# A change to a kernel

A Trainium2 kernel in raw Bass. Each change is traced through the code before it is run; then its result is given, and at the end why.

## The inputs

From the reference program:

~~~python
D_MODEL = 1024
BATCH = 1
SEQ = 512
DEPTH = 2
CHUNK = 64
Q_BLOCK = 128
N_MIXERS = 2
FOX_HEADS = 16
FOX_HEAD_DIM = D_MODEL // FOX_HEADS
HGRN_EXPAND = 128
HGRN_HEADS = D_MODEL // HGRN_EXPAND
HGRN_HEAD_DIM = HGRN_EXPAND
D_FF = -(-8 * D_MODEL // (3 * 256)) * 256
N_FOX = (DEPTH + 1) // 2
N_HGRN = DEPTH // 2
EPS = 1e-6
NORM_EPS = 1e-6
SB_HEADS = 8
SB_HEAD_DIM = 64
SB_WIDTH = SB_HEADS * SB_HEAD_DIM
POOL_WINDOWS = (2, 4, 8, 16)
POOL_GROUPS = len(POOL_WINDOWS)
POOL_WIDTH = D_MODEL - SB_WIDTH
POOL_GROUP_DIM = POOL_WIDTH // POOL_GROUPS
EVEN_IN_WIDTH = 3 * SB_WIDTH + POOL_WIDTH
EVEN_MIX_WIDTH = SB_WIDTH + POOL_WIDTH
GLA_HEADS = 4
GLA_KEY_WIDTH = D_MODEL // 2
GLA_VALUE_WIDTH = D_MODEL
GLA_KEY_DIM = GLA_KEY_WIDTH // GLA_HEADS
GLA_VALUE_DIM = GLA_VALUE_WIDTH // GLA_HEADS
GLA_GATE_RANK = 16
GLA_TAU = 16.0
ODD_IN_WIDTH = 2 * GLA_KEY_WIDTH + 2 * GLA_VALUE_WIDTH + GLA_GATE_RANK
FFN_HIDDEN = 2816
CONV_WIDTH = 3
N_EVEN = (DEPTH + 1) // 2
def setup_inputs(seed=0):
    out = dict(first_inputs(seed))
    for name, value in second_inputs(seed + 1).items():
        if name != "x":
            out[name + "_2"] = value
    return out
def setup_inputs(seed=0):
    import zlib
    import numpy as np
    out = dict(_drawn_inputs(seed))
    spreads = {}
    factors = {'hgrn_gnorm': 4.157,
     'mix_norm_even_2': 6.95,
     'sb_q_gain_2': 8.0,
     'sb_k_gain_2': 8.0,
     'mix_norm_odd_2': 5.328,
     'gla_b_a_2': 32.794,
     'gla_o_gain_2': 24.482,
     'ffn_norm_2': 5.411,
     'ffn_conv_b_2': 8.0}
    for name, (base, spread) in spreads.items():
        noise = np.random.default_rng([zlib.crc32(name.encode()), seed]).standard_normal(out[name].shape)
        drawn = base * np.exp(spread * noise) if base else spread * noise
        out[name] = __import__('jax').numpy.asarray(drawn.astype(out[name].dtype))
    for name, factor in factors.items():
        out[name] = (out[name] * factor).astype(out[name].dtype)
    return out
~~~

## The kernel

This version passes the check below. Parts that the changes do not touch are left out, as marked.

~~~python
from contextlib import ExitStack, contextmanager
import concourse.bass as bass
import numpy as np
from concourse import mybir
F32 = mybir.dt.float32
F32R = mybir.dt.float32r
U32 = mybir.dt.uint32
ACT = mybir.ActivationFunctionType
ALU = mybir.AluOpType
AX_X = mybir.AxisListType.X
P = 128
T = 512
TT = T // P
D = 1024
DT = D // P
FF = 2816
FT = FF // P
# ... lines 18 to 21 left out
EPS = 1e-6
# ... lines 23 to 53 left out
COL, _at = {}, 0
for _name, _n in (
    ("gain", 8 * DT), ("mix_even", DT), ("ffn_norm0", DT), ("mix_odd", DT), ("ffn_norm1", DT),
    ("fox_b", 1), ("lb_table", 3 * DT), ("hgrn_norm", 1), ("sb_q", 1), ("sb_k", 1), ("pool_scale", 4),
    ("gla_b", 4), ("gla_norm", 2), ("onehot", FOX_HEADS), ("conv0", 4 * 2 * FT), ("conv1", 4 * 2 * FT),
):
    COL[_name] = _at
    _at += _n
N_COLS = _at
PRE_GAIN = [COL["gain"], COL["gain"] + 2 * DT, COL["gain"] + 4 * DT, COL["gain"] + 6 * DT,
            COL["mix_even"], COL["ffn_norm0"], COL["mix_odd"], COL["ffn_norm1"]]
POST_GAIN = [COL["gain"] + DT, COL["gain"] + 3 * DT, COL["gain"] + 5 * DT, COL["gain"] + 7 * DT]
# ... lines 66 to 68 left out
def build(nc, io, stop=8):
# ... lines 70 to 75 left out
    with ExitStack() as ctx:
# ... lines 77 to 86 left out
        def sem(name):
            name = SHARED.get(name, (name,))[0]
            if name not in sems:
                sems[name] = ctx.enter_context(nc.semaphore(name))
            return sems[name]
        CREDITED = ("fx_out", "fx_turned", "hg_rstd", "hg_st", "hg_on", "hg_qe", "hg_lv", "hg_ms", "hg_lvl", "hg_scs", "hg_acc",
                    "hg_o", "hg_ds", "hg_sts", "hg_outh", "hg_out")
        def wait(eng, name, value):
            if isinstance(value, int) and value < 1:
                return
            of, base = SHARED.get(name, (name, 0))
            eng.wait_ge(sem(name), value + base + (of in CREDITED))
# ... lines 99 to 113 left out
        cols = fixed("cols", [P, N_COLS])
        ident = fixed("ident", [P, P])
        ones = fixed("ones", [P, P])
# ... lines 117 to 138 left out
        ps = [ctx.enter_context(nc.psum_tensor(f"bank{i}", [P, T], F32)) for i in range(8)]
# ... lines 140 to 144 left out
        mix_hi = nc.alloc_sbuf_tensor_at("mix_hi", [P, DT, T], F32R, offset=mix_at)
        mix_lo = nc.alloc_sbuf_tensor_at("mix_lo", [P, DT, T], F32R, offset=mix_at + 4 * DT * T)
# ... lines 147 to 157 left out
        def convert_dve(dve, slot, u, size):
            dve.wait_ge(sem("hi_ready"), u + 1)
            nc.vector.tensor_tensor(w_lo[:, slot, 0:size], raw[:, slot % 2, 0:size],
                                    w_hi[:, slot, 0:size].bitcast(F32), ALU.subtract).then_inc(sem("split_ready"), 1)
# ... lines 162 to 202 left out
        def act_square(act, q, i, par, src):
            if not isinstance(i, int) or 9 * q + i > 0:
                act.wait_ge(sem("sq_added"), 9 * q + i)
            nc.scalar.activation(sq[:, par, :], src, ACT.Square).then_inc(sem("sq_ready"), 1)
# ... lines 207 to 214 left out
        def pe_sum(pe, q):
            pe.wait_ge(sem("sq_added"), 9 * q + 9)
            nc.tensor.matmul(ps[7][:], ones[:], sq_sum[:], start=True, stop=True).then_inc(sem("ms_ready"), 1)
        def act_rstd(act, q):
            act.wait_ge(sem("ms_ready"), q + 1)
            nc.scalar.activation(ln_ms[:], ps[7][:], ACT.Ln, bias=EPS, scale=1.0 / D).then_inc(sem("ln_ready"), 1)
            act.wait_ge(sem("ln_ready"), q + 1)
            nc.scalar.activation(rstd[:], ln_ms[:], ACT.Exp, scale=-0.5).then_inc(sem("rstd_ready"), 1)
        def norm_dve(dve, s):
            q = PRE_SUM[s]
            dve.wait_ge(sem("rstd_ready"), q + 1)
            for i in range(DT + 1):
                if i < DT:
# ... lines 228 to 230 left out
                    nc.vector.scalar_tensor_tensor(tmp[:, i % 2, :], h[:, i, :], cols[:, g:g + 1], rstd[:], ALU.mult,
                                                   ALU.mult).then_inc(sem("xn_ready"), 1)
                if i:
                    k = i - 1
                    dve.wait_ge(sem("xhi_ready"), DT * s + k + 1)
                    nc.vector.tensor_tensor(x_lo[:, k, :], tmp[:, k % 2, :], x_hi[:, k, :].bitcast(F32),
                                            ALU.subtract).then_inc(sem("x_ready"), 1)
# ... lines 238 to 277 left out
        def end_dve(dve, s):
            if s < 4:
# ... lines 280 to 282 left out
                for i in range(DT + 2):
                    if i < DT:
# ... lines 285 to 287 left out
                        nc.vector.scalar_tensor_tensor(post_t[:, i % 2, :], y[:, i, :], cols[:, g:g + 1], rstd[:],
                                                       ALU.mult, ALU.mult).then_inc(sem("post_ready"), 1)
# ... lines 290 to 319 left out
        def act_ffn(act, s):
            f = s // 2
            def up_body(j, u, last):
                for p in range(2):
# ... lines 324 to 330 left out
                    else:
                        m = FT * (f - 2) + ft
                        cb = COL[f"conv{f - 2}"]
                        act.wait_ge(sem("gated_ready"), n + 2)
                        for half, buf in enumerate((conv_a, conv_g)):
                            used(act, u + 2 * p + half)
                            idx = 2 * ft + half
                            nc.scalar.activation(buf[:], ps[2 * p + half][:], ACT.Identity,
                                                 bias=cols[:, bass.ds(cb + 6 * FT + idx, 1)],
                                                 scale=cols[:, bass.ds(cb + 4 * FT + idx, 1)]).then_inc(sem("tap_ready"), 1)
# ... lines 341 to 354 left out
        def dve_ffn(dve, s):
            f = s // 2
            def up_body(j, u, last):
                for p in range(2):
# ... lines 359 to 361 left out
                    if f >= 2:
                        m = FT * (f - 2) + ft
                        cb = COL[f"conv{f - 2}"]
                        for half, buf in enumerate((conv_a, conv_g)):
                            idx = 2 * ft + half
                            dve.wait_ge(sem("tap_ready"), 2 * m + half + 1)
                            nc.vector.scalar_tensor_tensor(buf[:, 1:T], ps[2 * p + half][:, 0:T - 1],
                                                           cols[:, bass.ds(cb + 2 * FT + idx, 1)], buf[:, 1:T],
                                                           ALU.mult, ALU.add).then_inc(sem("tap1_ready"), 1)
                            dve.wait_ge(sem("tap1_ready"), 2 * m + half + 1)
                            ins = nc.vector.scalar_tensor_tensor(buf[:, 2:T], ps[2 * p + half][:, 0:T - 2],
                                                                 cols[:, bass.ds(cb + idx, 1)], buf[:, 2:T],
                                                                 ALU.mult, ALU.add)
# ... lines 375 to 383 left out
                    nc.vector.tensor_tensor(gated[:, p, :], silu[:, p, :], second, ALU.mult).then_inc(sem("gated_ready"), 1)
                    dve.wait_ge(sem("ahi_ready"), n + 1)
                    nc.vector.tensor_tensor(a_lo[:, ft, :], gated[:, p, :], a_hi[:, ft, :].bitcast(F32),
                                            ALU.subtract).then_inc(sem("a_ready"), 1)
# ... lines 388 to 397 left out
        def pe_out(pe, s, name, ready):
            def body(j, u, last):
                for c in range(4):
                    bank_free(pe, s, 4 * j + c) if (s, j, c) > (0, 0, 1) else None
                    pe.wait_ge(sem("split_ready"), u + c + 1)
                    for k in range(DT):
                        ready(pe, k)
                        ins = mm3(ps[c % 2][:], [w[:, c, k * P:(k + 1) * P] for w in (w_hi, w_lo)],
                                  [mix_hi[:, k, :], mix_lo[:, k, :]], k == 0, k == DT - 1)
# ... lines 407 to 550 left out
        def act_fox(act):
# ... lines 552 to 555 left out
            b = cols[:, COL["fox_b"]:COL["fox_b"] + 1]
            nc.scalar.activation(g_abs, ps[4][:], ACT.Abs, bias=b).then_inc(sem("fx_ls"), 1)
            act.wait_ge(sem("fx_ls"), 1)
            nc.scalar.activation(g_exp, g_abs, ACT.Exp, scale=-1.0).then_inc(sem("fx_ls"), 1)
            act.wait_ge(sem("fx_ls"), 2)
            nc.scalar.activation(g_abs, g_exp, ACT.Ln, bias=1.0).then_inc(sem("fx_ls"), 1)
            u0 = u_of("fox_qk")
            def exps(head, hd):
                for qt, maxed in ((3, 1), (2, 3), (0, 3), (1, 4)):
# ... lines 565 to 568 left out
                    nc.scalar.activation(prob[:, PROB_AT[qt]:PROB_AT[qt] + n], ps[S_BANK[qt]][:, S_AT[qt]:S_AT[qt] + n],
                                         ACT.Exp, bias=neg_max[:, hd, qt:qt + 1],
# ... lines 571 to 575 left out
            def output(head, hd, m):
                act.wait_ge(sem("fx_pv"), head + 1)
                r = ROWS[hd]
                nc.scalar.activation(mix_hi[r, m, :], ps[7][r, :], ACT.Copy).then_inc(sem("fx_outh"), 1)
            def step(p, par, do_proj, do_mix, last):
# ... lines 581 to 588 left out
                if do_proj:
# ... lines 590 to 592 left out
                    for hd in range(2):
                        nc.scalar.activation(q_hi[hd][ROWS[hd], :], ps[0][ROWS[hd], :], ACT.Copy,
                                             scale=0.125).then_inc(sem("fx_qh"), 1)
# ... lines 596 to 608 left out
        def dve_fox(dve):
# ... lines 610 to 614 left out
            nc.vector.tensor_tensor(gate_lo[:], gate_raw[:], gate_hi[:].bitcast(F32), ALU.subtract).then_inc(sem("fx_gate"), 2)
# ... lines 616 to 619 left out
            b = cols[:, COL["fox_b"]:COL["fox_b"] + 1]
# ... lines 621 to 624 left out
            nc.vector.tensor_tensor(log_f[:], c_sum[:], g_abs, ALU.subtract).then_inc(sem("fx_setup"), 1)
            dve.wait_ge(sem("fx_setup"), 2)
            nc.vector.tensor_tensor_scan(c_sum[:], fox_ones[:], log_f[:], 0.0, ALU.mult, ALU.add).then_inc(sem("fx_setup"), 1)
# ... lines 628 to 630 left out
            nc.vector.tensor_tensor(c_left[:], c_sum[:], c_head[:].bitcast(F32), ALU.subtract).then_inc(sem("fx_setup"), 1)
# ... lines 632 to 640 left out
            def forget(head):
                col = COL["onehot"] + head
                nc.vector.tensor_scalar(c_head[:], c_right[:].bitcast(F32), cols[:, bass.ds(col, 1)], None,
                                        ALU.mult).then_inc(sem("fx_c"), 1)
# ... lines 645 to 650 left out
            def normalise(head, hd):
# ... lines 652 to 654 left out
                for qt in range(TT):
                    sl = slice(PROB_AT[qt], PROB_AT[qt] + P * (qt + 1))
                    ins = nc.vector.tensor_scalar(prob[:, sl], prob[:, sl], rsums[:, hd, qt:qt + 1], None, ALU.mult)
                ins.then_inc(sem("fx_prob"), 1)
            def turned(head):
                for n_, (bank, at, n, to) in enumerate(PT_PARTS):
                    dve.wait_ge(sem("fx_pth"), 3 * head + n_ + 1)
                    ins = nc.vector.tensor_tensor(pt_lo[:, to:to + n], ps[bank][:, at:at + n],
                                                  pt_hi[:, to:to + n].bitcast(F32), ALU.subtract)
                ins.then_inc(sem("fx_pt"), 1)
            def output(head, hd, m):
                dve.wait_ge(sem("fx_outh"), head + 1)
                r = ROWS[hd]
                nc.vector.tensor_tensor(mix_lo[r, m, :], ps[7][r, :], mix_hi[r, m, :].bitcast(F32),
                                        ALU.subtract).then_inc(sem("fx_out"), 1)
            def step(p, par, do_proj, do_mix, last):
# ... lines 671 to 678 left out
                if do_proj:
                    for hd in range(2):
                        r = ROWS[hd]
                        dve.wait_ge(sem("fx_qh"), 2 * p + hd + 1)
                        nc.vector.scalar_tensor_tensor(q_lo[hd][r, :], ps[0][r, :], 0.125, q_hi[hd][r, :].bitcast(F32),
                                                       ALU.mult, ALU.subtract)
# ... lines 685 to 691 left out
                if do_proj:
                    dve.wait_ge(sem("fx_kh"), p + 1)
                    nc.vector.tensor_tensor(k_lo[:], ps[1][:], k_hi[:].bitcast(F32), ALU.subtract).then_inc(sem("fx_qk"), 1)
# ... lines 695 to 700 left out
        def pool_fox(pool):
            pool.wait_ge(sem("tokens_out"), 16)
            def stage(m, first):
# ... lines 704 to 707 left out
                nc.gpsimd.tensor_tensor(vs_lo[:], fv[:, m, :, :], vs_hi[:].bitcast(F32),
                                        ALU.subtract).then_inc(sem("fx_vs"), 1)
# ... lines 710 to 723 left out
        def stage(pool, v, vs, m, tag, used_name, used_per):
# ... lines 725 to 727 left out
            nc.gpsimd.tensor_tensor(vs[1][:], v[:, m, :, :], vs[0][:].bitcast(F32),
                                    ALU.subtract).then_inc(sem(tag + "_vs"), 1)
# ... lines 730 to 738 left out
        hgate = hg_g[:].rearrange("p (m t) -> p m t", m=8)
# ... lines 740 to 757 left out
        ho, hr = (hg.take(n, [P, T])[:] for n in ("ho", "hr"))
# ... lines 759 to 770 left out
            step(9, 1, False, False, True, True, True)
            step(10, 0, False, False, False, True, True)
        def less_middle(ve, out, l):
            if l == 3:
                v = lambda t: t.rearrange("p (g x) -> p g x", x=8)
                return ve.tensor_tensor(v(out), v(hb[:]), v(hb[:])[:, :, 3:4].to_broadcast([P, T // 8, 8]), ALU.subtract)
            b_, d_, half = halves(hb[:], l), halves(out, l), 32 >> l
            ref = b_[:, :, 0, half - 1:half].to_broadcast([P, T // (2 * half), half])
            ve.tensor_tensor(d_[:, :, 1, :], b_[:, :, 1, :], ref, ALU.subtract)
            return ve.tensor_tensor(d_[:, :, 0, :], ref, b_[:, :, 0, :], ALU.subtract)
        def pe_turn_kd(pe, bank, src):
            for tt in range(TT):
                ins = nc.tensor.transpose(ps[bank][:, tt * P:(tt + 1) * P], src[:, tt * P:(tt + 1) * P], ident[:])
            return ins
        def pe_hgrn(pe):
            pe_tokens(pe, 2, "hgrn_v", 16)
            pe.wait_ge(sem("tokens_out"), 32)
            pe_gates(pe, 2, "hgrn_g", 0)
            pe.wait_ge(sem("gates_out"), 8)
            u0 = u_of("hgrn_qf")
            def level(m, l):
                wait(pe, "hg_lvl", 4 * m + l + 1)
                wait(pe, "hg_acc", 4 * m + l - 1)
                key, query = (lx[0], lx[1]) if l == 3 else (lx[l % 2], lx[l % 2])
                for tt in range(TT):
                    sl = slice(tt * P, (tt + 1) * P)
# ... lines 797 to 803 stand in the diff
                if do_out:
# ... lines 805 to 815 stand in the diff
                if do_levels:
                    level(m, 0)
                    level(m, 1)
                    level(m, 2)
                if do_out:
                    wait(pe, "hg_scs", b + 1)
                    wait(pe, "hg_qes", b + 1)
                    wait(pe, "hg_sts", b + 1)
                    wait(pe, "hg_on", b)
                    for tt in range(TT):
                        mm3(ps[7][:, tt * P:(tt + 1) * P], [x[:, tt, :] for x in hvs], [x[:, tt * P:(tt + 1) * P] for x in scs],
                            True, False)
                        for c in (2 * tt, 2 * tt + 1):
                            if c:
                                sl = slice(c * CHUNK, (c + 1) * CHUNK)
                                ins = mm3(ps[7][:, sl], [x[:, c, :] for x in sts], [x[:, sl] for x in qe], False, c == 2 * tt + 1)
# ... lines 832 to 844 stand in the diff
        def act_hgrn(act):
            act.wait_ge(sem("hg_lb"), 1)
            nc.scalar.activation(lbt[:, 1:4, :], lbt[:, 1:4, :], ACT.Exp).then_inc(sem("hg_lbe"), 1)
            act_tokens(act, "hgrn_v", lambda cb, tt: hv[:, 2 * cb:2 * cb + 2, tt, :], 16)
# ... lines 849 to 855 stand in the diff
                c1 = lambda: ahead(convert_act, act, "hgrn_qf", 2 * par + 1, u0 + 2 * p + 1, last) if do_proj else None
                def kd_hi(half):
                    wait(act, "hg_kdt", b + 1)
                    wait(act, "hg_ds", b)
                    cp(kd[0][ROWS[half], half, :, :], ps[4][ROWS[half], :].rearrange("p (t c) -> p t c", t=TT), "hg_kdh")
                def level_hi(n, l, to, src):
                    wait(act, "hg_pr", 5 * m + n + 1)
                    wait(act, "hg_lv", 4 * m + l)
                    cp(to[0][:], src, "hg_prh")
                if do_levels:
                    used(act, u0 + 2 * m)
                    wait(act, "hg_qe", m)
                    cp(hq[:], ps[0][:], "hg_q")
# ... lines 869 to 874 stand in the diff
                    wait(act, "hg_sig", 3 * m + 1)
                    nc.scalar.activation(sg0, sg1, ACT.Ln, bias=1.0).then_inc(sem("hg_sig"), 1)
                if do_out:
                    kd_hi(1)
# ... lines 879 to 894 stand in the diff
                    cp(scs[0][:], sc[:], "hg_sch")
                c0()
                if do_levels:
                    wait(act, "hg_d0", m + 1)
                    ex(dl[0], dl[0], "hg_e")
                    wait(act, "hg_d", 4 * m + 1)
# ... lines 901 to 909 stand in the diff
                if do_out:
# ... lines 911 to 916 stand in the diff
                    ex(sg0, dl[1], "hg_e3", scale=-1.0)
                    wait(act, "hg_e3", m + 1)
                    ex(dl[1], dl[1], "hg_e")
                    level_hi(2, 1, lx[0], pr[0])
# ... lines 921 to 936 stand in the diff
                    cp(qe[0][:], pr[1], "hg_qeh")
            steps4(act, step)
            act_out(act, 2, "hgrn_out")
        def dve_hgrn(dve):
            lt = COL["lb_table"]
            row = lambda r: cols[:, lt + r * DT:lt + (r + 1) * DT]
            dve.wait_ge(sem("x_ready"), 8 * 2 + 8)
            n = [0]
            def link(ins, name="hg_setup"):
                n[0] += 1
                ins.then_inc(sem(name), 1)
                dve.wait_ge(sem(name), n[0])
            link(nc.vector.tensor_tensor(lbt[:, 0, :], row(0), row(1), ALU.max))
            link(nc.vector.tensor_tensor(lbt[:, 0, :], lbt[:, 0, :], row(2), ALU.max))
            for r in range(3):
                ins = nc.vector.tensor_tensor(lbt[:, 1 + r, :], row(r), lbt[:, 0, :], ALU.subtract)
            ins.then_inc(sem("hg_lb"), 1)
            for t in kd:
                nc.vector.memset(t[ROWS[1], 0, :, :].bitcast(F32), 0.0)
                nc.vector.memset(t[ROWS[0], 1, :, :].bitcast(F32), 0.0)
            link(nc.vector.memset(sc[:], 0.0))
            dve.wait_ge(sem("hg_lbe"), 1)
            link(nc.vector.tensor_tensor(lbt[:, 6, :], lbt[:, 1, :], lbt[:, 2, :], ALU.add))
            link(nc.vector.tensor_tensor(lbt[:, 4, :], lbt[:, 6, :], lbt[:, 3, :], ALU.add))
            link(nc.vector.reciprocal(lbt[:, 5, :], lbt[:, 4, :]))
            link(nc.vector.tensor_tensor(lbt[:, 6, :], lbt[:, 6, :], lbt[:, 5, :], ALU.mult))
            link(nc.vector.tensor_scalar(lbt[:, 7, :], lbt[:, 6, :], -1.0, 1.0, ALU.mult, ALU.add))
            dve_ahead_only(dve, "hgrn_v")
            dve_ahead_only(dve, "hgrn_g")
# ... lines 966 to 972 stand in the diff
                def take(head, l):
                    nc.vector.copy_predicated(sc[:].rearrange("p (t c) -> p t c", t=TT),
                                              lv_mask[:, l:l + 1, :].to_broadcast([P, TT, P]),
                                              ps[2 + l % 2][:].rearrange("p (t c) -> p t c", t=TT)).then_inc(sem("hg_acc"), 1)
                def product(l):
                    wait(dve, "hg_e", 4 * m + l + 1)
                    out, e_ = halves(pr[l % 2], l), halves(dl[l % 2], l)
                    nc.vector.tensor_tensor(out[:, :, 1, :], halves(hq[:], l)[:, :, 1, :], e_[:, :, 1, :], ALU.mult)
                    tt_(out[:, :, 0, :], halves(hk[:], l)[:, :, 0, :], e_[:, :, 0, :], ALU.mult, "hg_pr")
                def level_lo(n, to, src, name="hg_lvl"):
                    wait(dve, "hg_prh", 5 * m + n + 1)
                    ins = nc.vector.tensor_tensor(to[1][:], src, to[0][:].bitcast(F32), ALU.subtract)
                    ins.then_inc(sem(name), 1)
                def f_and_k():
                    wait(dve, "hg_sig", 3 * m + 3)
                    wait(dve, "hg_kd", m)
                    lb = [lbt[:, r, bass.ds(m, 1)] for r in (6, 7)]
                    nc.vector.tensor_scalar(dl[0], sg1, lb[1], lb[0], ALU.mult, ALU.add).then_inc(sem("hg_f"), 1)
                    wait(dve, "hg_f", m + 1)
                    nc.vector.tensor_scalar(hk[:], dl[0], -1.0, 1.0, ALU.mult, ALU.add).then_inc(sem("hg_k"), 1)
                if do_levels:
                    used(dve, u0 + 2 * m + 1)
                    wait(dve, "hg_pr", 5 * m)
                    nc.vector.tensor_scalar(sg0, ps[1][:], -80.0, None, ALU.max).then_inc(sem("hg_fl"), 1)
                if do_out:
                    wait(dve, "hg_lv", 4 * b + 4)
                    wait(dve, "hg_ds", b)
                    wait(dve, "hg_acc", 4 * b + 3)
                    for half in range(2):
                        wait(dve, "hg_kdh", 2 * b + half + 1)
                        r = ROWS[half]
                        ins = nc.vector.tensor_tensor(kd[1][r, half, :, :], ps[4][r, :].rearrange("p (t c) -> p t c", t=TT),
                                                      kd[0][r, half, :, :].bitcast(F32), ALU.subtract)
                        if half == 0:
                            take(b, 3)
                    ins.then_inc(sem("hg_kds"), 1)
                if do_levels:
                    f_and_k()
                if do_out:
                    wait(dve, "hg_qeh", b + 1)
                    wait(dve, "hg_o", b)
                    tt_(qe[1][:], pr[1], qe[0][:].bitcast(F32), ALU.subtract, "hg_qes")
                if do_levels:
                    wait(dve, "hg_lf", m + 1)
                    nc.vector.tensor_scalar(sg1, sg0, LOG_F_MIN, None, ALU.max).then_inc(sem("hg_lfc"), 1)
                    wait(dve, "hg_lfc", m + 1)
                    wait(dve, "hg_eb", m)
                    wait(dve, "hg_d", 4 * m)
                    nc.vector.tensor_tensor_scan(hb[:], scan_mask[:], sg1, 0.0, ALU.mult, ALU.add).then_inc(sem("hg_b"), 1)
# ... lines 1022 to 1038 stand in the diff
                    wait(dve, "hg_lv", 4 * m)
                    level_lo(0, lx[0], pr[0])
                if do_out:
                    wait(dve, "hg_sch", b + 1)
# ... lines 1043 to 1051 stand in the diff
                    wait(dve, "hg_sts", b)
                    for c in range(1, NCH):
                        ds_ = ps[5 + (c - 1) // 4][:, ((c - 1) % 4) * P:((c - 1) % 4 + 1) * P]
                        if c == 1:
                            nc.vector.tensor_copy(st[:, 1, :], ds_).then_inc(sem("hg_st"), 1)
                        else:
                            wait(dve, "hg_st", 7 * b + c - 1)
                            nc.vector.scalar_tensor_tensor(st[:, c, :], st[:, c - 1, :], dec[:, c - 1:c], ds_, ALU.mult,
                                                           ALU.add).then_inc(sem("hg_st"), 1)
                if do_levels:
                    wait(dve, "hg_lvl", 4 * m + 1)
                    product(2)
                c0()
# ... lines 1065 to 1070 stand in the diff
                    level_lo(2, lx[0], pr[0])
                    take(m, 0)
                    wait(dve, "hg_e", 4 * m + 4)
                    wait(dve, "hg_lvl", 4 * m + 2)
                    tt_(pr[1], hq[:], dl[1], ALU.mult, "hg_pr")
# ... lines 1076 to 1087 stand in the diff
                    v = lambda t: t.rearrange("p (g x) -> p g x", x=CHUNK)
                    wait(dve, "hg_ed", m + 1)
                    wait(dve, "hg_lvl", 4 * m + 4)
                    tt_(pr[0], hk[:], dl[0], ALU.mult, "hg_kd")
                    wait(dve, "hg_eb", m + 1)
                    wait(dve, "hg_lq", m + 1)
                    tt_(pr[1], hq[:], sg1, ALU.mult, "hg_qe")
                    take(m, 2)
                    wait(dve, "hg_st", 7 * m)
                    nc.vector.tensor_copy(dec[:], v(sg1)[:, :, CHUNK - 1]).then_inc(sem("hg_dec"), 1)
            steps4(dve, step)
            dve_out(dve, 2, "hgrn_out")
        def pool_hgrn(pool):
            pool.wait_ge(sem("x_ready"), 8 * 2 + 1)
            nc.gpsimd.dma_start(lv_mask[:], io["lv_mask"]).then_inc(sem("hg_consts"), 16)
            nc.gpsimd.dma_start(scan_mask[:], io["scan_mask"]).then_inc(sem("hg_consts"), 16)
            pool.wait_ge(sem("tokens_out"), 32)
            def head(m):
                wait(pool, "hg_b", m + 1)
                wait(pool, "hg_pr", 5 * m)
                less_middle(nc.gpsimd, dl[1], 1).then_inc(sem("hg_d"), 1)
                wait(pool, "hg_pr", 5 * m + 1)
                less_middle(nc.gpsimd, dl[0], 2).then_inc(sem("hg_d"), 1)
                wait(pool, "hg_pr", 5 * m + 2)
                less_middle(nc.gpsimd, dl[1], 3).then_inc(sem("hg_d"), 1)
                wait(pool, "hg_pr", 5 * m + 3)
                v = lambda t: t.rearrange("p (g x) -> p g x", x=CHUNK)
                last_b = v(hb[:])[:, :, CHUNK - 1:CHUNK].to_broadcast([P, NCH, CHUNK])
                nc.gpsimd.tensor_tensor(v(dl[0]), last_b, v(hb[:]), ALU.subtract).then_inc(sem("hg_d"), 1)
                stage(pool, hv, hvs, m, "hg", "hg_o", 1)
# ... lines 1118 to 1133 left out
        s_ones = sb.take("ones", [P, T])
# ... lines 1135 to 1202 left out
        def act_sb(act):
# ... lines 1204 to 1208 left out
            for i in range(4):
                wait(act, "sb_mixed", i + 1)
                c = COL["pool_scale"] + i
                nc.scalar.activation(B[i % 2], ps[4 + i][:], ACT.Copy, scale=cols[:, c:c + 1]).then_inc(sem("sb_pscaled"), 1)
                wait(act, "sb_pscaled", i + 1)
                wait(act, "sb_pool_out", i)
                nc.scalar.activation(mix_hi[:, 4 + i, :], B[i % 2], ACT.Copy).then_inc(sem("sb_phi"), 1)
            u0 = u_of("sb_qk")
            def rstd_of(bank, n, out):
                wait(act, "sb_ms", n)
                nc.scalar.activation(out, ps[bank][:], ACT.Ln, bias=EPS, scale=1.0 / SB_DIM).then_inc(sem("sb_ln"), 1)
                wait(act, "sb_ln", n)
                nc.scalar.activation(out, out, ACT.Exp, scale=-0.5).then_inc(sem("sb_rstd"), 1)
            def front(head):
# ... lines 1223 to 1230 left out
                nc.scalar.activation(s_prob[:], s_abs[:], ACT.Exp, scale=-1.0).then_inc(sem("sb_e"), 1)
                wait(act, "sb_e", head + 1)
                nc.scalar.activation(s_abs[:], s_prob[:], ACT.Ln, bias=1.0).then_inc(sem("sb_l"), 1)
# ... lines 1234 to 1241 left out
            def output(head, hd, m):
                wait(act, "sb_pv", head + 1)
                r = ROWS[hd]
                nc.scalar.activation(mix_hi[r, m, :], ps[7][r, :], ACT.Copy).then_inc(sem("sb_outh"), 1)
            def step(p, par, do_proj, do_mix, last):
# ... lines 1247 to 1254 left out
                if do_proj:
                    for n, (raw_, bank) in enumerate(((qraw, 0), (kraw, 1))):
# ... lines 1257 to 1259 left out
                        nc.scalar.activation(B[n], ps[bank][:], ACT.Square).then_inc(sem("sb_square"), 1)
# ... lines 1261 to 1264 left out
                if do_proj:
# ... lines 1266 to 1270 left out
                    for hd in range(2):
                        nc.scalar.activation(sq_hi[hd][ROWS[hd], :], qraw[ROWS[hd], :], ACT.Copy, scale=0.125).then_inc(sem("sb_qh"), 1)
# ... lines 1273 to 1279 left out
        def dve_sb(dve):
# ... lines 1281 to 1290 left out
            for i in range(4):
# ... lines 1292 to 1305 left out
                nc.vector.tensor_tensor(dst[:, 0:16], src[:, 0:16], p_inv[:, i, :], ALU.mult)
                nc.vector.tensor_scalar(dst[:, 16:T], src[:, 16:T], 1.0 / width, None, ALU.mult).then_inc(sem("sb_window"), 1)
                k += 1
                wait(dve, "sb_window", k)
                nc.vector.tensor_tensor(px[:, i, :], dst, px[:, i, :], ALU.subtract).then_inc(sem("sb_pooled"), 1)
            for i in range(4):
                wait(dve, "sb_phi", i + 1)
                nc.vector.tensor_tensor(mix_lo[:, 4 + i, :], B[i % 2], mix_hi[:, 4 + i, :].bitcast(F32),
                                        ALU.subtract).then_inc(sem("sb_pool_out"), 1)
            u0 = u_of("sb_qk")
            def remaining(head):
# ... lines 1317 to 1322 left out
                for qt in range(TT):
# ... lines 1324 to 1327 left out
                    nc.vector.tensor_tensor_scan(rev, s_ones[:, 0:n], rev, 0.0, ALU.mult, ALU.add).then_inc(sem("sb_cum"), 1)
                for qt in range(TT):
# ... lines 1330 to 1333 left out
                    nc.vector.tensor_tensor(s_abs[:, sl], z, s_sum[:, sl], ALU.subtract).then_inc(sem("sb_left"), 1)
            def turned(head):
                for n_, (bank, at, n, to) in enumerate(PT_PARTS):
                    wait(dve, "sb_pth", 3 * head + n_ + 1)
                    ins = nc.vector.tensor_tensor(spt_lo[:, to:to + n], ps[bank][:, at:at + n],
                                                  spt_hi[:, to:to + n].bitcast(F32), ALU.subtract)
                ins.then_inc(sem("sb_pt"), 1)
            def output(head, hd, m):
                wait(dve, "sb_outh", head + 1)
                r = ROWS[hd]
                nc.vector.tensor_tensor(mix_lo[r, m, :], ps[7][r, :], mix_hi[r, m, :].bitcast(F32),
                                        ALU.subtract).then_inc(sem("sb_out"), 1)
            def step(p, par, do_proj, do_mix, last):
# ... lines 1347 to 1355 left out
                if do_proj:
                    wait(dve, "sb_rstd", 2 * p + 1)
                    nc.vector.scalar_tensor_tensor(qraw[:], qraw[:], cols[:, COL["sb_q"]:COL["sb_q"] + 1], B[3], ALU.mult,
                                                   ALU.mult).then_inc(sem("sb_qkn"), 1)
                    wait(dve, "sb_rstd", 2 * p + 2)
                    nc.vector.scalar_tensor_tensor(kraw[:], kraw[:], cols[:, COL["sb_k"]:COL["sb_k"] + 1], B[4], ALU.mult,
                                                   ALU.mult).then_inc(sem("sb_qkn"), 1)
                    wait(dve, "sb_qkn", 2 * p + 2)
                    for hd in range(2):
                        r = ROWS[hd]
                        wait(dve, "sb_qh", 2 * p + hd + 1)
                        nc.vector.scalar_tensor_tensor(sq_lo[hd][r, :], qraw[r, :], 0.125, sq_hi[hd][r, :].bitcast(F32),
                                                       ALU.mult, ALU.subtract)
                    wait(dve, "sb_kh", p + 1)
                    nc.vector.tensor_tensor(sk_lo[:], kraw[:], sk_hi[:].bitcast(F32), ALU.subtract).then_inc(sem("sb_qk"), 1)
# ... lines 1371 to 1402 left out
        def pe_gla(pe):
# ... lines 1404 to 1419 left out
            def step(p, par, do_proj, do_mix, last):
# ... lines 1421 to 1439 left out
                if do_mix:
# ... lines 1441 to 1450 left out
                    nc.tensor.matmul(ps[3][:], ones[:], B[2], start=True, stop=True).then_inc(sem("gla_ms"), 1)
            steps(pe, 4, step)
            pe_out(pe, 6, "gla_out", lambda e, k: wait(e, "gla_out", k + 1))
        def act_gla(act):
# ... lines 1455 to 1459 left out
            for i in range(4):
                wait(act, "gla_logit", i + 1)
                c = COL["gla_b"] + i
                nc.scalar.activation(g_ls[:, i, :], ps[4 + i][:], ACT.Abs, bias=cols[:, c:c + 1]).then_inc(sem("gla_abs"), 1)
            wait(act, "gla_abs", 4)
            nc.scalar.activation(g_ls[:], g_ls[:], ACT.Exp, scale=-1.0).then_inc(sem("gla_exp"), 1)
            wait(act, "gla_exp", 1)
            nc.scalar.activation(g_ls[:], g_ls[:], ACT.Ln, bias=1.0).then_inc(sem("gla_ln"), 1)
            act_gates(act, "gla_r", ggate)
            u0 = u_of("gla_qk")
            def step(p, par, do_proj, do_mix, last):
# ... lines 1471 to 1474 left out
                if do_mix:
# ... lines 1476 to 1487 left out
                    for vt in range(2):
                        nc.scalar.activation(B[vt + 2], ps[7 if vt == 0 else 2][:], ACT.Square).then_inc(sem("gla_sq"), 1)
                    wait(act, "gla_ms", m + 1)
                    nc.scalar.activation(B[3], ps[3][:], ACT.Ln, bias=EPS, scale=1.0 / 256).then_inc(sem("gla_rstd"), 1)
                    wait(act, "gla_rstd", 2 * m + 1)
                    nc.scalar.activation(B[4], B[3], ACT.Exp, scale=-0.5).then_inc(sem("gla_rstd"), 1)
                    for vt in range(2):
                        wait(act, "gla_og", 2 * m + vt + 1)
                        nc.scalar.activation(mix_hi[:, 2 * m + vt, :], B[2 + vt], ACT.Copy).then_inc(sem("gla_outh"), 1)
                if do_proj:
                    used(act, u0 + 2 * p)
                    wait(act, "gla_qs", p)
                    nc.scalar.activation(gq[:], ps[0][:], ACT.Copy, scale=float(P) ** -0.5).then_inc(sem("gla_q"), 1)
                    wait(act, "gla_diff", p + 1)
                    nc.scalar.activation(B[0], B[1], ACT.Exp, scale=1.0 / GLA_TAU).then_inc(sem("gla_decay"), 1)
                    nc.scalar.activation(gdec[:], gcum[:, bass.ds(p, 1), :].rearrange("p a (g x) -> p (a g) x", x=CHUNK)[:, :, CHUNK - 1],
                                         ACT.Exp, scale=1.0 / GLA_TAU).then_inc(sem("gla_dec"), 1)
            steps(act, 4, step)
            act_out(act, 6, "gla_out")
        def dve_gla(dve):
# ... lines 1508 to 1512 left out
            nc.vector.tensor_tensor(g_lo[:], g_raw[:], g_hi[:].bitcast(F32), ALU.subtract).then_inc(sem("gla_gate"), 1)
            dve_ahead_only(dve, "gla_v")
            for i in range(4):
                wait(dve, "gla_abs", i + 1)
                c = COL["gla_b"] + i
                nc.vector.tensor_scalar(gcum[:, i, :], ps[4 + i][:], cols[:, c:c + 1], 0.0, ALU.add, ALU.min).then_inc(sem("gla_min"), 1)
            wait(dve, "gla_min", 4)
            wait(dve, "gla_ln", 1)
            for i in range(4):
                nc.vector.tensor_tensor(g_ls[:, i, :], gcum[:, i, :], g_ls[:, i, :], ALU.subtract).then_inc(sem("gla_la"), 1)
            for i in range(4):
                wait(dve, "gla_la", i + 1)
                nc.vector.tensor_tensor_scan(gcum[:, i, :], g_scan[:], g_ls[:, i, :], 0.0, ALU.mult, ALU.add).then_inc(sem("gla_cum"), 1)
# ... lines 1526 to 1528 left out
            def step(p, par, do_proj, do_mix, last):
# ... lines 1530 to 1533 left out
                if do_mix:
                    for half in range(2):
                        wait(dve, "gla_kdh", 2 * m + half + 1)
                        r = ROWS[half]
                        ins = nc.vector.tensor_tensor(gkd[1][r, half, :, :], ps[2][r, :].rearrange("p (t c) -> p t c", t=TT),
                                                      gkd[0][r, half, :, :].bitcast(F32), ALU.subtract)
                    ins.then_inc(sem("gla_kds"), 1)
                    wait(dve, "gla_qh", m + 1)
                    nc.vector.tensor_tensor(gqs[1][:], gq[:], gqs[0][:].bitcast(F32), ALU.subtract).then_inc(sem("gla_qs"), 1)
                    wait(dve, "gla_dec", m + 1)
                    for c in range(NCH):
# ... lines 1545 to 1548 left out
                        else:
                            wait(dve, "gla_st", 8 * m + c)
                            nc.vector.scalar_tensor_tensor(gst[:, c, :], gst[:, c - 1, :], gdec[:, c:c + 1], ds_, ALU.mult,
                                                           ALU.add).then_inc(sem("gla_st"), 1)
                    for half in range(2):
                        wait(dve, "gla_sth", 2 * m + half + 1)
                        sl = slice(4 * half, 4 * half + 4)
                        nc.vector.tensor_tensor(gsts[1][:, sl, :], gst[:, sl, :], gsts[0][:, sl, :].bitcast(F32),
                                                ALU.subtract).then_inc(sem("gla_sts"), 1)
# ... lines 1558 to 1560 left out
                    for vt in range(2):
                        g = COL["gla_norm"] + vt
                        nc.vector.scalar_tensor_tensor(B[2 + vt], ps[7 if vt == 0 else 2][:], cols[:, g:g + 1], B[4], ALU.mult,
                                                       ALU.mult).then_inc(sem("gla_on"), 1)
                    for vt in range(2):
                        wait(dve, "gla_on", 2 * m + vt + 1)
                        nc.vector.tensor_tensor(B[2 + vt], B[2 + vt], ggate[:, 2 * m + vt, :], ALU.mult).then_inc(sem("gla_og"), 1)
                    for vt in range(2):
                        wait(dve, "gla_outh", 2 * m + vt + 1)
                        nc.vector.tensor_tensor(mix_lo[:, 2 * m + vt, :], B[2 + vt], mix_hi[:, 2 * m + vt, :].bitcast(F32),
                                                ALU.subtract).then_inc(sem("gla_out"), 1)
                if do_proj:
# ... lines 1573 to 1575 left out
                    nc.vector.tensor_tensor(v(B[1]), cum[:, :, CHUNK - 1:CHUNK].to_broadcast([P, NCH, CHUNK]), cum,
                                            ALU.subtract).then_inc(sem("gla_diff"), 1)
                    wait(dve, "gla_decay", p + 1)
                    used(dve, u0 + 2 * p + 1)
                    nc.vector.tensor_tensor(B[1], ps[1][:], B[0], ALU.mult).then_inc(sem("gla_kd"), 1)
# ... lines 1581 to 1594 left out
        def _(sp):
            sp.dma_start(cols[:], io["cols"]).then_inc(sem("consts_loaded"), 16)
            sp.dma_start(ident[:], io["ident"]).then_inc(sem("consts_loaded"), 16)
            sp.dma_start(ones[:], io["ones"]).then_inc(sem("consts_loaded"), 16)
# ... lines 1599 to 1679 left out
def _cols(i):
    f = lambda a: a.reshape(-1, P).T
    c = np.zeros((P, N_COLS), np.float32)
    def put(name, a):
        c[:, COL[name]:COL[name] + a.shape[1]] = a
# ... lines 1685 to 1689 left out
    for a in range(0, P, 32):
        c[a:a + FOX_HEADS, COL["fox_b"]] = i["fox_b_f"][0]
        c[a:a + FOX_HEADS, COL["onehot"]:COL["onehot"] + FOX_HEADS] = np.eye(FOX_HEADS)
    put("lb_table", f(i["hgrn_lb_table"]))
    put("hgrn_norm", f(i["hgrn_gnorm"]))
# ... lines 1695 to 1703 left out
def layout(i):
# ... lines 1705 to 1707 left out
    a = {
        "x": i["x"][0].T.reshape(DT, P, T),
        "cols": _cols(i),
        "ident": np.eye(P, dtype=np.float32),
        "ones": np.ones((P, P), np.float32),
        "negmask": np.where(np.arange(P)[:, None] >= np.arange(P)[None, :], 0.0, NEG).astype(np.float32),
        "negmask_strict": np.where(np.arange(P)[:, None] > np.arange(P)[None, :], 0.0, NEG).astype(np.float32),
        "block_ones": np.kron(np.eye(2), np.ones((64, 64))).astype(np.float32),
# ... lines 1716 to 1756 left out
~~~

## The check

Each version is built for the chip and then run in the instruction-level simulator with its race detector on. The run must end, and the outputs must be finite and agree with the reference within bounds. A version can fail by a data race, a semaphore race, a deadlock, NaN or inf, wrong values, a read of memory that it has not written, or a refusal by the build. The simulator fills memory that was never written with NaN and refuses most reads of bytes that still belong to an earlier tile.

## Change 1, to the kernel above

~~~diff
--- before.py
+++ after.py
@@ -797,7 +797,7 @@
                     ins = mm3(ps[2 + l % 2][:, sl], [x[:, sl] for x in key], [x[:, sl] for x in query], True, True)
                 ins.then_inc(sem("hg_lv"), 1)
             def step(p, par, do_proj, do_levels, do_out, do_norm, last):
-                m, b, c = p - 1, p - 2, p - 3
+                m, b, o = p - 1, p - 2, p - 3
                 if do_proj:
                     wait(pe, "hg_q", p)
                     pe_unit(pe, 2, 2 * par, u0 + 2 * p, 0)
@@ -805,11 +805,13 @@
                     wait(pe, "hg_kds", b + 1)
                     wait(pe, "hg_vs", b + 1)
                     wait(pe, "hg_st", 7 * b)
-                    wait(pe, "hg_rstd", 2 * b - 1)
                     for c in range(NCH - 1):
                         out = ps[5 + c // 4][:, (c % 4) * P:(c % 4 + 1) * P]
                         ins = mm3(out, [x[:, c % 2, c // 2, :] for x in kd], [x[:, c // 2, :] for x in hvs], True, True)
                     ins.then_inc(sem("hg_ds"), 1)
+                if do_norm:
+                    wait(pe, "hg_sq", o + 1)
+                    nc.tensor.matmul(ps[4][:], ones[:], ho, start=True, stop=True).then_inc(sem("hg_ms"), 1)
                 if do_proj:
                     wait(pe, "hg_fl", p)
                     pe_unit(pe, 2, 2 * par + 1, u0 + 2 * p + 1, 1)
@@ -832,13 +834,10 @@
                     ins.then_inc(sem("hg_o"), 1)
                 if do_levels:
                     level(m, 3)
-                if do_out:
-                    wait(pe, "hg_sq", b + 1)
-                    wait(pe, "hg_st", 7 * b + 7)
-                    nc.tensor.matmul(ps[6][:], ones[:], ho, start=True, stop=True).then_inc(sem("hg_ms"), 1)
                 if do_levels:
                     wait(pe, "hg_kd", m + 1)
                     wait(pe, "hg_kds", m)
+                    wait(pe, "hg_rstd", 2 * b - 1)
                     pe_turn_kd(pe, 4, pr[0]).then_inc(sem("hg_kdt"), 1)
             steps4(pe, step)
             pe_out(pe, 2, "hgrn_out", lambda e, k: wait(e, "hg_out", k + 1))
@@ -849,7 +848,7 @@
             act_gates(act, "hgrn_g", hgate)
             u0 = u_of("hgrn_qf")
             def step(p, par, do_proj, do_levels, do_out, do_norm, last):
-                m, b, c = p - 1, p - 2, p - 3
+                m, b, o = p - 1, p - 2, p - 3
                 ex = lambda out, src, name, **k: nc.scalar.activation(out, src, ACT.Exp, **k).then_inc(sem(name), 1)
                 cp = lambda out, src, name: nc.scalar.activation(out, src, ACT.Copy).then_inc(sem(name), 1)
                 c0 = lambda: ahead(convert_act, act, "hgrn_qf", 2 * par, u0 + 2 * p, last) if do_proj else None
@@ -869,6 +868,11 @@
                     wait(act, "hg_fl", m + 1)
                     wait(act, "hg_dec", m)
                     ex(sg1, sg0, "hg_sig", scale=-1.0)
+                if do_norm:
+                    wait(act, "hg_o", o + 1)
+                    wait(act, "hg_outh", o)
+                    wait(act, "hg_out", o)
+                    nc.scalar.activation(ho, ps[7][:], ACT.Square).then_inc(sem("hg_sq"), 1)
                 if do_out:
                     kd_hi(0)
                 if do_levels:
@@ -879,16 +883,9 @@
                 if do_levels:
                     wait(act, "hg_sig", 3 * m + 2)
                     ex(sg1, sg0, "hg_sig", scale=-1.0)
-                if do_norm:
-                    wait(act, "hg_ms", c + 1)
-                    wait(act, "hg_on", c)
-                    nc.scalar.activation(hr, ps[6][:], ACT.Ln, bias=EPS, scale=1.0 / P).then_inc(sem("hg_rstd"), 1)
                 if do_levels:
                     wait(act, "hg_f", m + 1)
                     nc.scalar.activation(sg0, dl[0], ACT.Ln).then_inc(sem("hg_lf"), 1)
-                if do_norm:
-                    wait(act, "hg_rstd", 2 * c + 1)
-                    ex(hr, hr, "hg_rstd", scale=-0.5)
                 if do_out:
                     wait(act, "hg_acc", 4 * b + 4)
                     wait(act, "hg_o", b)
@@ -901,9 +898,6 @@
                     ex(dl[1], dl[1], "hg_e")
                     level_hi(0, 0, lx[0], pr[0])
                     level_hi(1, 0, lx[1], pr[1])
-                if do_norm:
-                    wait(act, "hg_og", c + 1)
-                    cp(mix_hi[:, c, :], ho, "hg_outh")
                 if do_levels:
                     wait(act, "hg_d", 4 * m + 2)
                     ex(dl[0], dl[0], "hg_e")
@@ -911,6 +905,13 @@
                     wait(act, "hg_st", 7 * b + 7)
                     wait(act, "hg_o", b)
                     cp(sts[0][:, 1:NCH, :], st[:, 1:NCH, :], "hg_sth")
+                if do_norm:
+                    wait(act, "hg_ms", o + 1)
+                    wait(act, "hg_on", o)
+                    nc.scalar.activation(hr, ps[4][:], ACT.Ln, bias=EPS, scale=1.0 / P).then_inc(sem("hg_rstd"), 1)
+                if do_norm:
+                    wait(act, "hg_rstd", 2 * o + 1)
+                    ex(hr, hr, "hg_rstd", scale=-0.5)
                 if do_levels:
                     wait(act, "hg_d", 4 * m + 3)
                     wait(act, "hg_lfc", m + 1)
@@ -921,16 +922,15 @@
                     wait(act, "hg_b", m + 1)
                     ex(sg1, hb[:], "hg_eb")
                     level_hi(3, 2, lx[1], pr[1])
+                if do_norm:
+                    wait(act, "hg_og", o + 1)
+                    cp(mix_hi[:, o, :], ho, "hg_outh")
+                if do_levels:
                     wait(act, "hg_d", 4 * m + 4)
                     ex(dl[0], dl[0], "hg_ed")
                 c1()
                 if do_levels:
                     level_hi(4, 3, lx[0], pr[0])
-                if do_out:
-                    wait(act, "hg_o", b + 1)
-                    wait(act, "hg_outh", b)
-                    wait(act, "hg_out", b)
-                    nc.scalar.activation(ho, ps[7][:], ACT.Square).then_inc(sem("hg_sq"), 1)
                 if do_levels:
                     wait(act, "hg_qe", m + 1)
                     wait(act, "hg_o", m)
@@ -966,7 +966,7 @@
             dve.wait_ge(sem("hg_consts"), 32)
             u0 = u_of("hgrn_qf")
             def step(p, par, do_proj, do_levels, do_out, do_norm, last):
-                m, b, c = p - 1, p - 2, p - 3
+                m, b, o = p - 1, p - 2, p - 3
                 tt_ = lambda out, a, c, op, name: nc.vector.tensor_tensor(out, a, c, op).then_inc(sem(name), 1)
                 c0 = lambda: ahead(convert_dve, dve, "hgrn_qf", 2 * par, u0 + 2 * p, last) if do_proj else None
                 c1 = lambda: ahead(convert_dve, dve, "hgrn_qf", 2 * par + 1, u0 + 2 * p + 1, last) if do_proj else None
@@ -1022,17 +1022,10 @@
                     wait(dve, "hg_b", m + 1)
                     wait(dve, "hg_k", m + 1)
                     less_middle(nc.vector, dl[0], 0).then_inc(sem("hg_d0"), 1)
-                if do_norm:
-                    wait(dve, "hg_rstd", 2 * c + 2)
-                    g = COL["hgrn_norm"]
-                    nc.vector.scalar_tensor_tensor(ho, ps[7][:], cols[:, g:g + 1], hr, ALU.mult, ALU.mult).then_inc(sem("hg_on"), 1)
                 if do_levels:
                     wait(dve, "hg_q", m + 1)
                     wait(dve, "hg_kdt", m)
                     product(0)
-                if do_norm:
-                    wait(dve, "hg_on", c + 1)
-                    tt_(ho, ho, hgate[:, c, :], ALU.mult, "hg_og")
                 if do_levels:
                     wait(dve, "hg_qes", m)
                     product(1)
@@ -1043,9 +1036,6 @@
                     tt_(scs[1][:], sc[:], scs[0][:].bitcast(F32), ALU.subtract, "hg_scs")
                 if do_levels:
                     level_lo(1, lx[1], pr[1])
-                if do_norm:
-                    wait(dve, "hg_outh", c + 1)
-                    tt_(mix_lo[:, c, :], ho, mix_hi[:, c, :].bitcast(F32), ALU.subtract, "hg_out")
                 if do_out:
                     wait(dve, "hg_ds", b + 1)
                     wait(dve, "hg_dec", b + 1)
@@ -1065,6 +1055,10 @@
                 if do_out:
                     wait(dve, "hg_sth", b + 1)
                     tt_(sts[1][:, 1:NCH, :], st[:, 1:NCH, :], sts[0][:, 1:NCH, :].bitcast(F32), ALU.subtract, "hg_sts")
+                if do_norm:
+                    wait(dve, "hg_rstd", 2 * o + 2)
+                    g = COL["hgrn_norm"]
+                    nc.vector.scalar_tensor_tensor(ho, ps[7][:], cols[:, g:g + 1], hr, ALU.mult, ALU.mult).then_inc(sem("hg_on"), 1)
                 if do_levels:
                     wait(dve, "hg_lv", 4 * m + 1)
                     wait(dve, "hg_scs", m)
@@ -1076,12 +1070,19 @@
                     wait(dve, "hg_e3", m + 1)
                     wait(dve, "hg_lvl", 4 * m + 3)
                     tt_(pr[0], hk[:], sg0, ALU.mult, "hg_pr")
+                if do_norm:
+                    wait(dve, "hg_on", o + 1)
+                    tt_(ho, ho, hgate[:, o, :], ALU.mult, "hg_og")
                 c1()
                 if do_levels:
                     wait(dve, "hg_lv", 4 * m + 2)
                     wait(dve, "hg_acc", 4 * m + 1)
                     level_lo(3, lx[1], pr[1], "hg_lq")
                     take(m, 1)
+                if do_norm:
+                    wait(dve, "hg_outh", o + 1)
+                    tt_(mix_lo[:, o, :], ho, mix_hi[:, o, :].bitcast(F32), ALU.subtract, "hg_out")
+                if do_levels:
                     wait(dve, "hg_lv", 4 * m + 3)
                     wait(dve, "hg_acc", 4 * m + 2)
                     level_lo(4, lx[0], pr[0])
~~~

### Trace

1. Hunks in order.
- PE `step`: third index renamed `c` to `o`; `wait(pe, "hg_rstd", 2 * b - 1)` leaves the `do_out` block before the `hg_ds` matmuls (banks 5, 6).
- PE: the `hg_ms` matmul moves one step later, under `do_norm`, from `ps[6]` to `ps[4]`, waiting on `hg_sq` o+1.
- PE: the old matmul goes with its waits `hg_sq` b+1 and `hg_st` 7b+7; `hg_rstd` 2b-1 now precedes `pe_turn_kd(pe, 4, ...)`.
- ACT: the Square of `ps[7]` into `ho` moves from the end of step p (head b) to early in step p+1 (head o).
- ACT: Ln and Exp on `hr` move after the `hg_sth` copy and read `ps[4]`; the `mix_hi` copy moves after `level_hi(3, ...)`.
- DVE: the `hg_on`, `hg_og` and `hg_out` pieces move later in the step; `c` becomes `o`.

2. The rename. DVE has `for c in range(1, NCH)` inside `do_out`, ahead of the new norm pieces. A leftover `c` would be 7 there. Every moved DVE line uses `o` (`2 * o + 2`, `hgate[:, o, :]`, `mix_lo[:, o, :]`), ACT uses `o` throughout, and PE uses only `o + 1`. The `tt_` lambda has its own parameter `c`. No statement rebinds `o`.

3. Which steps run which blocks. The printed tail calls are step 9 (out, norm) and step 10 (norm only). With m=p-1, b=p-2, o=p-3 over eight heads, levels covers p=1..8, out 2..9, norm 3..10. The earlier `steps4` calls are left out.
For the moved PE wait: p=1 gives -3 and p=2 gives -1, both skipped if p is an integer; p=3 gives 1. In a register form, the credit of one would make p=2 a wait for 0. Since the flags differ at p=0, 1, 2 and 3, steps 0, 1 and 2 need separate calls.

4. Bank 4, `ms` over the transposed kd: can the matmul overwrite kd while ACT or DVE reads it? At step p, PE first runs `wait(pe, "hg_kds", b + 1)` in `do_out`. DVE emits `hg_kds` after both halves have been read, each after `hg_kdh`, so ACT's reads are complete too. For p=9 that is `hg_kds` 8, the last head. Step 10 has no `do_out`, but nothing has been transposed since step 8.

5. Bank 4, transpose over `ms`: can `pe_turn_kd` land before Ln has read? Ln for o makes `hg_rstd` 2o+1 = 2p-5, and the wait is 2b-1 = 2p-5. At p=3 both are 1, at p=6 both are 7, at p=8 both are 11. The increment hangs on the Ln itself, so it marks that read's completion. Exactly matched.

6. Bank 4, `ms` over `ms`: step 9 has no levels, hence no `hg_rstd` wait, and step 10 writes `ps[4]` again. The step 10 matmul waits `hg_sq` 8. Square of head 7 waits `hg_outh` 7 and `hg_out` 7, and `hg_out` of head 6 follows `hg_on`, which waited `hg_rstd` 14. The Ln of head 6 is therefore finished. The chain through `hg_out` closes it.

7. Banks 5 and 6 without the `hg_rstd` wait. Nothing but `hg_ds` results now lies there: c=0..3 in bank 5, c=4..6 in bank 6. DVE's readers emit seven `hg_st` per head and PE waits `hg_st` 7b before rewriting. The dropped `hg_st` 7b+7 protected `ps[6]` from the old `ms`; that write is gone.

8. Bank 7. Head o is written at step p-1 and ends in `hg_o` o+1, for which Square waits. The DVE `hg_on` read waits `hg_rstd` 2o+2, reached through `hg_ms` and `hg_sq`, so the ACT and DVE reads do not overlap. The Trainium skill's PSUM page says even two reads of one bank and quadrant collide, so this order matters. PE's next write waits `hg_on` b = o+1, issued in this same step. At p=9 this is 7, from head 6; after step 10 no new hgrn head is written.

9. `ho` and `hr`. Square writes `ho` after `hg_out` o, the last reader of head o-1. PE reads it after `hg_sq`; DVE overwrites it after `hg_rstd` 2o+2, which follows `hg_ms`. The `hg_og` multiply waits `hg_on`, ACT's copy waits `hg_og`, and `mix_lo` waits `hg_outh`. Ln rewrites `hr` only after `hg_on` o. Same-engine in-place Exp keeps `wait(act, "hg_rstd", 2 * o + 1)`.
At p=3, `hg_outh`, `hg_out` and `hg_on` wait for 0 plus the credit; all three are in `CREDITED`.

10. Deadlock, middle step p=5 (m=4, b=3, o=2).
- ACT's early Square needs `hg_o` 3 and `hg_out` 2, both from step 4. It then does kd_hi, so DVE reaches `hg_kds` 4.
- PE: `hg_kds`, `hg_ds`, then `hg_sq` 3, `hg_ms` 3. None depends on this step's `hg_on`.
- ACT reaches Ln after `hg_sth`, which needs `hg_st` 28 from DVE. DVE gets there and through `product(2)` before its `hg_on` wait.
- DVE then waits `hg_sth` 4 and `hg_rstd` 6, both from ACT lines that precede `level_hi(2, ...)`. ACT's preceding waits (`hg_pr` 21, 22, `hg_d` 18) come from earlier DVE and Pool work.
- DVE emits `hg_og` before `c1()`. ACT copies `mix_hi` before its own `c1()`, after `level_hi(3, ...)`, which needs `hg_pr` 24 and `hg_lv` 18. DVE emits that `hg_pr` before `hg_og`, and PE levels 0 and 1 need only `hg_lvl` 17, 18 and `hg_acc` 15, 16.
- DVE's `hg_outh` 3 is thus reachable; then `level_lo(4)`, PE level 3, `hg_kd`, and the transpose with `hg_rstd` 5 already met.
- PE's output needs `hg_on` 3, emitted without any need for `hg_o` 4. ACT's last wait `hg_o` 4 follows. No cycle appears.

11. Step 9 and 10 deadlock. Step 9: Square of head 6, `hg_ms`, `hg_sth` 8, rstd, `hg_on` 7, then PE output makes `hg_o` 8. Step 10: Square, ms, Ln, `hg_on`, `hg_og`, `hg_outh`, `hg_out` run as a straight chain, which then feeds `pe_out` through `hg_out`.

12. Orders lost with the removed waits. ACT's old `hg_ms` wait implied PE level 3 was done; `level_hi` still waits `hg_lv` 4m. The old Square implied `hg_o` b+1 before `qe[0]` is rewritten; `wait(act, "hg_o", m)` has the same value. DVE's old `hg_outh` wait before `product(2)` is not needed: `hg_lvl` 4m+1 follows `hg_prh` for `pr[0]`. The `scs[1]` and `sts[1]` writes follow `hg_o` b from `hg_qes`.

13. Semaphore totals per head are unchanged (one `hg_sq`, one `hg_ms`, two `hg_rstd`), and each has one incrementing engine apart from the credit, so later phases that share a counter see the same base. Operands are the same types; a 512-wide fp32 output fills just one bank, legal for `ps[4]`.

14. Weighing. No fault followed from a printed line. The riskiest access is the new `ms` matmul into bank 4, closed by `hg_kds` b+1 before it and `hg_rstd` 2b-1 after it, with `hg_out` covering step 10. The unseen `steps4` head is the remaining doubt. The forecast is that the version will pass.

Verdict before the run: it passes the check (chance of passing: 90 in 100).

### Result

The version passed the check.

## Why change 1 passed

A near version deadlocked:

~~~text
DeadlockException: Deadlock detected!
simulate(): machine quiescent with 12 timeline(s) still parked — deadlock:
  Core 0: ACT waits for PE, PE waits for ACT.
  The program has branches, so an instruction said to be still to come may never run.
  Core 0: ACT is stuck at I-10647 (EventSemaphore, just before kernel.py:911): hg_ms (Sem123) is 1 and must be >= 2. PE I-3986 (Matmult, kernel.py:814) would add 1, but PE is stuck at it; 5 more instructions would add to it.
[cut]
~~~

From that version to this one (the hunks that bear on the fault; 4 others are left out):

~~~diff
--- before.py
+++ after.py
@@ -798,5 +798,5 @@
                 ins.then_inc(sem("hg_lv"), 1)
             def step(p, par, do_proj, do_levels, do_out, do_norm, last):
-                m, b, c = p - 1, p - 2, p - 3
+                m, b, o = p - 1, p - 2, p - 3
                 if do_proj:
                     wait(pe, "hg_q", p)
@@ -811,5 +811,5 @@
                     ins.then_inc(sem("hg_ds"), 1)
                 if do_norm:
-                    wait(pe, "hg_sq", c + 1)
+                    wait(pe, "hg_sq", o + 1)
                     nc.tensor.matmul(ps[4][:], ones[:], ho, start=True, stop=True).then_inc(sem("hg_ms"), 1)
                 if do_proj:
@@ -967,5 +967,5 @@
             u0 = u_of("hgrn_qf")
             def step(p, par, do_proj, do_levels, do_out, do_norm, last):
-                m, b, c = p - 1, p - 2, p - 3
+                m, b, o = p - 1, p - 2, p - 3
                 tt_ = lambda out, a, c, op, name: nc.vector.tensor_tensor(out, a, c, op).then_inc(sem(name), 1)
                 c0 = lambda: ahead(convert_dve, dve, "hgrn_qf", 2 * par, u0 + 2 * p, last) if do_proj else None
@@ -1057,5 +1057,5 @@
                     tt_(sts[1][:, 1:NCH, :], st[:, 1:NCH, :], sts[0][:, 1:NCH, :].bitcast(F32), ALU.subtract, "hg_sts")
                 if do_norm:
-                    wait(dve, "hg_rstd", 2 * c + 2)
+                    wait(dve, "hg_rstd", 2 * o + 2)
                     g = COL["hgrn_norm"]
                     nc.vector.scalar_tensor_tensor(ho, ps[7][:], cols[:, g:g + 1], hr, ALU.mult, ALU.mult).then_inc(sem("hg_on"), 1)
@@ -1072,6 +1072,6 @@
                     tt_(pr[0], hk[:], sg0, ALU.mult, "hg_pr")
                 if do_norm:
-                    wait(dve, "hg_on", c + 1)
-                    tt_(ho, ho, hgate[:, c, :], ALU.mult, "hg_og")
+                    wait(dve, "hg_on", o + 1)
+                    tt_(ho, ho, hgate[:, o, :], ALU.mult, "hg_og")
                 c1()
                 if do_levels:
@@ -1081,6 +1081,6 @@
                     take(m, 1)
                 if do_norm:
-                    wait(dve, "hg_outh", c + 1)
-                    tt_(mix_lo[:, c, :], ho, mix_hi[:, c, :].bitcast(F32), ALU.subtract, "hg_out")
+                    wait(dve, "hg_outh", o + 1)
+                    tt_(mix_lo[:, o, :], ho, mix_hi[:, o, :].bitcast(F32), ALU.subtract, "hg_out")
                 if do_levels:
                     wait(dve, "hg_lv", 4 * m + 3)
~~~

The version holds because the norm code uses a name that no loop rebinds. PE's `do_out` block runs `for c in range(NCH - 1)` before the new `do_norm` block. In Python that loop overwrites the step's local `c`, and with NCH = 512 / 64 = 8 it leaves 6.

The near version then issued `wait(pe, "hg_sq", c + 1)` as a wait for 7 (plus any shared base), where head 0 at p=3 needs 1. ACT makes one `hg_sq` per head, and then waits for `hg_ms`: `o + 1` is 1 plus the credit, the message's "must be >= 2" against 1. The message stops PE at the matmul that would add it. The message does not print PE's semaphore, so naming `hg_sq` is an inference from the lines that differ.

`wait(pe, "hg_sq", o + 1)` keeps the right value. On DVE, `for c in range(1, NCH)` likewise leaves 7 before the moved `hg_rstd`, `hg_on` and `hg_outh` pieces; the rename covers these too (not run separately). Before change 1 PE did not use the step's `c` after its loop, and DVE's norm pieces stood ahead of theirs. The rule comes from the code's Python scoping; the message shows the deadlock.

On a chip. No chip run of this version is shown, and a pass in the simulator leaves that open.

The trace in hindsight. The forecast was right. Step 2 decided it: "A leftover `c` would be 7 there" and "No statement rebinds `o`". It named the DVE loop only; PE's `for c in range(NCH - 1)`, which leaves 6 and explains the near deadlock, went unmentioned, although "PE uses only `o + 1`" closes it. No step is found false. The recounts hold: 2p-5 on both sides in step 5, `hg_rstd` 14 in step 6, and the p=5 values in step 10. Step 3 rested on the left-out `steps4` calls; the pass settles that doubt for the simulator.

To carry over. When code that uses a step index moves below a Python loop in the same function, check whether that loop's variable has the index's name, and compute the value each later wait then gets, on every engine.
